# A change to a kernel

A Trainium2 kernel in Tile for eight cores. Each change is traced through the code before it is run; then its result is given, and at the end why.

## The inputs

From the reference program:

~~~python
D_MODEL = 1024
BATCH = 1
SEQ = 128
DEPTH = 2
DEC_BATCH = 1
DEC_SEQ = 1024
PAST_LEN = 256
GRID_W = 64
N_EVEN = (DEPTH + 1) // 2
N_ODD = DEPTH // 2
A_WIDTH = D_MODEL // 2
HEAD_DIM = 64
N_HEADS_A = A_WIDTH // HEAD_DIM
WIN_H_MAX = 8
WIN_W = 16
B_WIDTH = D_MODEL - A_WIDTH
POOL_WINDOWS = (2, 4, 8, 16)
N_POOL = len(POOL_WINDOWS)
POOL_GROUP = B_WIDTH // N_POOL
C_WIDTH = D_MODEL
CONV_K = 31
D_FF = 2816
FFN_CONV_K = 3
N_MOD = 6
Q_BLOCK = 128
EPS = 1e-6
NEG_INF = -1e30
kernel_name = "hybrid_natten_pool_conformer_dit_step"
_drawn_inputs = setup_float32
def setup_float32(seed: int = 0) -> dict:
    key = jax.random.key(0)
    ks = jax.random.split(key, 32)
    f32 = jnp.float32
    def nrm(k, shape, s):
        return jax.random.normal(k, shape, f32) * s
    def gain(k, shape):
        return 1.0 + 0.02 * jax.random.normal(k, shape, f32)
    D = D_MODEL
    return {
        "x_prompt": nrm(ks[0], (BATCH, SEQ, D), 1.0),
        "x_sample": nrm(ks[1], (DEC_BATCH, DEC_SEQ, D), 1.0),
        "cache_k": nrm(ks[2], (DEC_BATCH, N_EVEN, PAST_LEN, N_HEADS_A, HEAD_DIM), 1.0),
        "cache_v": nrm(ks[3], (DEC_BATCH, N_EVEN, PAST_LEN, N_HEADS_A, HEAD_DIM), 1.0),
        "c": nrm(ks[4], (DEC_BATCH, D), 1.0),
        "c_ctx": nrm(ks[5], (D,), 1.0),
        "norm_mix": gain(ks[6], (DEPTH, D)),
        "norm_ffn": gain(ks[7], (DEPTH, D)),
        "w_mod": nrm(ks[8], (DEPTH, D, N_MOD * D), 0.5 * D ** -0.5),
        "b_mod": nrm(ks[9], (DEPTH, N_MOD * D), 0.02),
        "w_in_ab": nrm(ks[10], (N_EVEN, D, 3 * A_WIDTH + B_WIDTH), D ** -0.5),
        "q_gain": gain(ks[11], (N_EVEN, HEAD_DIM)),
        "k_gain": gain(ks[12], (N_EVEN, HEAD_DIM)),
        "rpb": nrm(ks[13], (N_EVEN, N_HEADS_A, 2 * WIN_H_MAX - 1, 2 * WIN_W - 1), 0.1),
        "pool_w": nrm(ks[14], (N_EVEN, N_POOL, POOL_GROUP, POOL_GROUP), POOL_GROUP ** -0.5),
        "pool_scale": gain(ks[15], (N_EVEN, B_WIDTH)),
        "w_out_ab": nrm(ks[16], (N_EVEN, A_WIDTH + B_WIDTH, D), (A_WIDTH + B_WIDTH) ** -0.5),
        "conv_pw1": nrm(ks[17], (N_ODD, D, 2 * C_WIDTH), D ** -0.5),
        "conv_dw": nrm(ks[18], (N_ODD, CONV_K, C_WIDTH), CONV_K ** -0.5),
        "conv_dw_b": nrm(ks[19], (N_ODD, C_WIDTH), 0.02),
        "conv_ln_g": gain(ks[20], (N_ODD, C_WIDTH)),
        "conv_ln_b": nrm(ks[21], (N_ODD, C_WIDTH), 0.02),
        "conv_pw2": nrm(ks[22], (N_ODD, C_WIDTH, D), C_WIDTH ** -0.5),
        "ffn_w_in": nrm(ks[23], (DEPTH, D, 2 * D_FF), D ** -0.5),
        "ffn_conv_w": nrm(ks[24], (DEPTH, FFN_CONV_K, 2 * D_FF), FFN_CONV_K ** -0.5),
        "ffn_conv_b": nrm(ks[25], (DEPTH, 2 * D_FF), 0.02),
        "ffn_w_out": nrm(ks[26], (DEPTH, D_FF, D), D_FF ** -0.5),
    }
def setup_float32(seed=0):
    import zlib
    import numpy as np
    out = dict(_drawn_inputs(seed))
    spreads = {}
    factors = {'cache_k': 16.342,
     'cache_v': 14.204,
     'norm_mix': 2.806,
     'norm_ffn': 6.423,
     'q_gain': 8.0,
     'k_gain': 9.862,
     'rpb': 64.0,
     'pool_scale': 8.0,
     'conv_dw_b': 24.15,
     'conv_ln_g': 200.0,
     'conv_ln_b': 191.179,
     'ffn_conv_b': 7.008}
    for name, (base, spread) in spreads.items():
        noise = np.random.default_rng([zlib.crc32(name.encode()), seed]).standard_normal(out[name].shape)
        drawn = base * np.exp(spread * noise) if base else spread * noise
        out[name] = __import__('jax').numpy.asarray(drawn.astype(out[name].dtype))
    for name, factor in factors.items():
        out[name] = (out[name] * factor).astype(out[name].dtype)
    return out
def setup_inputs():
    return {k: jnp.asarray(v).astype(jnp.bfloat16) for k, v in setup_float32(0).items()}
~~~

## The kernel

This version passes the check below. Parts that the changes do not touch are left out, as marked.

~~~python
import contextlib
import ml_dtypes
import numpy as np
from concourse import bass, mybir
from concourse.expressions import smax, smin
BF = mybir.dt.bfloat16
F32 = mybir.dt.float32
A = mybir.AluOpType
AF = mybir.ActivationFunctionType
ET = mybir.EngineType
G = [list(range(8))]
EPS = 1e-6
NEG = -1e30
W = 148
WI = 146
# ... lines 16 to 31 left out
def band_tables():
    tab = np.zeros((4, 128, 6, 128), np.float32)
    def window(n, w):
        m = np.zeros((n, n), np.float64)
        for t in range(n):
            lo = min(max(t - w // 2, 0), n - 1)
            hi = min(max(t - w // 2 + w - 1, 0), n - 1)
# ... lines 39 to 79 left out
def kernel(tc, ins, outs):
# ... lines 81 to 93 left out
    def dep(inst, name, sync=True):
        cls = mybir.DependencyClass.Sync if sync else mybir.DependencyClass.NoSync
        tc.add_manual_dep(inst, name, mybir.DependencyInfo(cls, mybir.DependencyReason.DATA), reason="order")
    with contextlib.ExitStack() as es:
        P1 = es.enter_context(tc.sbuf_pool(name="persist", bufs=1))
        RING = es.enter_context(tc.sbuf_pool(name="ring", bufs=21))
        WK = es.enter_context(tc.sbuf_pool(name="work", bufs=3))
        psum = {}
        def psum_phase(name, **bufs):
# ... lines 103 to 105 left out
            pool = psum["es"].enter_context(tc.psum_pool(name=name, bufs=8, reuse_waits="tile"))
            psum["pool"] = pool
            psum["bufs"] = bufs
        def mm(shape, dt=F32, tag="mm"):
            return psum["pool"].tile(shape, dt, tag=tag, name=tag, bufs=psum["bufs"][tag])
        def P(shape, dt, name, tag=None):
            return P1.tile(shape, dt, name=name, tag=tag or name)
# ... lines 113 to 117 left out
        gates = []
# ... lines 119 to 133 left out
        def kchunk(src2d, c0, k0=0, nk=8):
            def f(t):
                cols = slice(c0, c0 + 256) if isinstance(c0, int) else bass.ds(c0, 256)
                v = src2d[k0 * 128 : (k0 + nk) * 128, cols].rearrange("(k p) n -> p k n", p=128)
                yield t[:, 0:nk, :], v
            return wload(f)
        def mchunk(l, c0, parts=1):
# ... lines 141 to 146 left out
        def rowset(name, n):
            t = P([n, 128], BF, "row_" + name)
            state = [0]
            def add(eng, key, ap2d):
# ... lines 151 to 189 left out
        ident = cb[:, 0:128]
# ... lines 191 to 233 left out
        def warm(n, cols=512):
            p = mm([128, 512], tag="mm" if "mm" in psum["bufs"] else "op")
            for _ in range(n):
                nc.tensor.matmul(p[:, 0:cols], ones128, ones[:, 0:cols], start=True, stop=True)
        warm(8)
        pars = {}
        def transpose_rows(name, t):
            n = t.shape[0]
            p = mm([128, n], BF, tag="mm" if "mm" in psum["bufs"] else "tp")
            nc.tensor.transpose(p[:], t[:], ident[0:n, 0:n])
# ... lines 244 to 246 left out
        def pcol(key, i=0, n=1):
            name, r = rows[key]
            return pars[name][:, r + i : r + i + n]
        sc = P([128, 2], BF, "sc")
        ce = P([128, 2], F32, "ce")
        snd1 = P([128, 8, 2, WI], BF, "snd1", tag="snd1")
# ... lines 253 to 257 left out
        nc.vector.tensor_scalar(out=ce[:], in0=cc_[:], scalar1=-1.0, scalar2=40.0, op0=A.mult, op1=A.min)
        nc.scalar.activation(ce[:], ce[:], AF.Exp)
        nc.scalar.activation(ce[:], ce[:], AF.Ln, bias=one[:])
        nc.scalar.activation(ce[:], ce[:], AF.Exp, scale=-1.0)
# ... lines 262 to 264 left out
        nc.vector.tensor_tensor(out=sc[:], in0=ce[:], in1=cc_[:], op=A.mult)
        def modmm(ps, i0, t, n=16):
# ... lines 267 to 274 left out
        def modsum(dst, every, bias, between=lambda: None):
            n = dst.shape[1]
            nc.vector.tensor_reduce(
                out=dst.rearrange("p j t -> p (j t)"),
                in_=every[:].rearrange("p r j t -> p (j t) r"),
                axis=mybir.AxisListType.X,
                op=A.add,
            )
            between()
            nc.vector.tensor_tensor(out=dst, in0=dst, in1=bias.unsqueeze(2).broadcast_to([128, n, 2]), op=A.add)
        def coll(dst, src, **kw):
            with tc.collective(replica_groups=G, shared_outs=[dst], sems=1) as cc:
                inc = cc.remote_dma_broadcast_einops(dst, src, remote_sem=cc.sems[0], **kw)
                cc.wait_inc(cc.sems[0], inc, acquire=[dst])
        def gather(dst, src, pat):
            coll(dst[:], src[:], repeat=pat)
        def a2a(dst, src):
            coll(dst[:], src[:], rearrange="R p S f -> S p R f")
        mod = [P([128, 48, 2], F32, "mod0"), P([128, 48, 2], F32, "mod1")]
        def winc(part):
            return [kchunk(ins["w_in_ab"][0], part * 512 + c * 256) for c in range(2)]
        psm = mm([128, 16, 2])
# ... lines 297 to 301 left out
        gather(every0, mine0, "R p j t -> S p R j t")
        x0 = P([128, 8, W], F32, "x0", tag="xa")
        xps = [mm([128, 2, W]) for _ in range(4)]
# ... lines 305 to 314 left out
        sqs = [WK.tile([128, 2, W], BF, tag="sq2", name="sq2", bufs=4) for _ in range(4)]
        for squares, copies in (((0, 1), ()), ((), (2, 3)), ((2, 3), ()), ((), (0, 1))):
            for k2 in squares:
                nc.scalar.activation(sqs[k2][:], xps[k2][:], AF.Square, scale=1.0 / 32)
# ... lines 319 to 321 left out
        ssn = mm([128, W])
        for i in range(8):
            nc.tensor.matmul(ssn[:], ones128, sqs[i // 2][:, i % 2, :], start=(i == 0), stop=(i == 7))
        def rsq(dst, src, e=eps):
            n = src.shape[-1]
            t = WK.tile([128, 296], F32, tag="lnv", name="lnv", bufs=2)
            tv = t[:, 0:n]
            nc.scalar.activation(tv, src, AF.Ln, bias=e[:])
            return nc.scalar.activation(dst, tv, AF.Exp, scale=-0.5)
# ... lines 331 to 333 left out
        xr = P([128, 8, W], F32, "xr0", tag="xA")
        def xnorm(k2, eng):
            eng.tensor_tensor(
                out=xr[:, 2 * k2 : 2 * k2 + 2, :],
                in0=x0[:, 2 * k2 : 2 * k2 + 2, :],
                in1=rs0[:].unsqueeze(1).broadcast_to([128, 2, W]),
                op=A.mult,
# ... lines 341 to 347 stand in the diff
        modsum(mod[0][:, 0:16, :], every0, pcol("b_mod0", 0, 16), lambda: xnorm(1, nc.vector))
        xnorm(2, nc.vector)
        def mod_scale(l, chunk, gname, name):
            t = P([128, 8, 2], F32, name)
            g = pcol(gname, 8 * l, 8).unsqueeze(2).broadcast_to([128, 8, 2])
            nc.vector.scalar_tensor_tensor(
                out=t[:], in0=mod[l][:, 8 * chunk : 8 * chunk + 8, :], scalar=1.0, in1=g, op0=A.add, op1=A.mult
# ... lines 355 to 362 left out
        cx = slice(130, 147)
        h0f = P([128, 8, 17], F32, "h0f")
        nc.vector.tensor_tensor(out=h0f[:], in0=xr[:, :, cx], in1=ctx_bc(A0, 0), op=A.mult)
        nc.vector.tensor_tensor(out=h0[:, :, cx], in0=h0f[:], in1=ctx_bc(mod[0], 0), op=A.add)
        hc_w = nc.gpsimd.tensor_tensor(out=hf[:, :, cx], in0=h0f[:], in1=ctx_bc(mod[0], 0), op=A.add)
        for t, src in (
# ... lines 369 to 371 left out
        ):
            dep(nc.gpsimd.dma_start(out=t[:], in_=src).ins, hc_w.ins.name)
        sx = slice(1, 130)
        for k in range(8):
            a_, b_ = A0[:, k, 0:1], mod[0][:, k, 0:1]
            if k % 2:
                nc.scalar.activation(h0[:, k, sx], xr[:, k, sx], AF.Identity, bias=b_, scale=a_)
            else:
                nc.vector.tensor_scalar(out=h0[:, k, sx], in0=xr[:, k, sx], scalar1=a_, scalar2=b_, op0=A.mult, op1=A.add)
        for k in range(8):
            a_, b_ = A0[:, k, 0:1], mod[0][:, k, 0:1]
            if k in (1, 4, 7):
                nc.scalar.activation(hf[:, k, sx], xr[:, k, sx], AF.Identity, bias=b_, scale=a_)
            else:
                e = nc.gpsimd if k in (2, 5) else nc.vector
                e.tensor_scalar(out=hf[:, k, sx], in0=xr[:, k, sx], scalar1=a_, scalar2=b_, op0=A.mult, op1=A.add)
            nc.vector.tensor_tensor(out=h0l[:, k, 1:147], in0=hf[:, k, 1:147], in1=h0[:, k, 1:147], op=A.subtract)
        rcv1 = P([128, 8, 2, WI], BF, "rcv1", tag="rcv1")
        sndv = P([128, 8, WI], BF, "sndv")
        rcvv = P([128, 8, WI], BF, "rcvv")
        rcv2 = P([128, 8, W], BF, "rcv2", tag="rcv2")
        kvall = P([128, 8, 128], BF, "kvall")
        everyb = P([128, 8, 32, 2], F32, "everyb", tag="Bf")
        qg = P([128, 1], F32, "qg")
        kg = P([128, 1], F32, "kg")
        def proj(chunks, hs, mids=None):
            ps = [mm([128, 2, WI]) for _ in range(2)]
# ... lines 399 to 414 left out
        def head_sq(ps):
            sq = WK.tile([128, 2, WI], BF, tag="qsq", name="qsq", bufs=4)
            nc.scalar.activation(sq[:], ps[:], AF.Square)
            return sq
        def head_scale(sq):
            s2 = mm([128, 2 * WI])
            nc.tensor.matmul(s2[:], blk, sq[:].rearrange("p j w -> p (j w)"), start=True, stop=True)
            rr = WK.tile([128, 2, WI], F32, tag="qr", name="qr", bufs=3)
# ... lines 423 to 425 left out
        def slots(t, pair, e, a):
            v = t[:, 4 * pair : 4 * pair + 4].rearrange("p (t e) a w -> p t e a w", e=2)
            return v[:, :, e, a, :]
        def vslots(pair, e):
            return sndv[:, 4 * pair : 4 * pair + 4, :].rearrange("p (t e) w -> p t e w", e=2)[:, :, e, :]
        def k_out(pair, ps, rr):
            for e in range(2):
                o = 64 * e
                w = nc.vector.scalar_tensor_tensor(
                    out=slots(snd1, pair, e, 1)[0:64],
# ... lines 436 to 438 left out
                    op0=A.mult,
                    op1=A.mult,
                )
            return w
        qf = [WK.tile([128, 2, WI], F32, tag="qf", name="qf", bufs=2) for _ in range(2)]
        def q_scale(pair, ps, rr):
            nc.vector.scalar_tensor_tensor(out=qf[pair][:], in0=ps[:], scalar=qg[:], in1=rr[:], op0=A.mult, op1=A.mult)
        def q_hi(pair, copy):
            for e in range(2):
                o = 64 * e
                copy[e](slots(snd1, pair, e, 0)[o : o + 64], qf[pair][o : o + 64])
        def q_lo(pair):
            for e in range(2):
                o, u = 64 * e, 64 - 64 * e
                w = nc.vector.tensor_tensor(
                    out=slots(snd1, pair, e, 0)[u : u + 64],
                    in0=qf[pair][o : o + 64],
                    in1=slots(snd1, pair, e, 0)[o : o + 64],
                    op=A.subtract,
                )
            return w
        def one(w, hs, mids=None):
            ps = mm([128, 2, WI])
# ... lines 462 to 482 left out
        nc.vector.tensor_scalar(out=qg[:], in0=pcol("q_gain"), scalar1=1.0, scalar2=None, op0=A.mult)
        nc.vector.tensor_scalar(out=kg[:], in0=pcol("k_gain"), scalar1=8.0, scalar2=None, op0=A.mult)
        def k_fin():
            krr = [head_scale(q) for q in ksq]
            for pair in range(2):
# ... lines 488 to 494 stand in the diff
        q1 = one(winq[1], (h0, h0l), {5: [lambda: q_fin(0, q0, q0sq)]})
        q1sq = head_sq(q1)
        snd_w = []
        def bias_tables():
            for j0, n in ((0, 8), (8, 7)):
                pm = mm([128, 8, 64])
                nc.tensor.matmul(pm[:, 0:n, :], flip, mraw[:, j0 : j0 + n, :], start=True, stop=False)
                nc.tensor.matmul(
                    pm[:, 0:n, :], ident, vneg_t.unsqueeze(1).broadcast_to([128, n, 64]), start=False, stop=True
                )
                for e in range(2):
                    h0_, h1_ = 64 * e, 64 * e + 64
                    copy = nc.scalar.copy if e else nc.vector.tensor_copy
                    copy(mbig[h0_:h1_, j0 + e : j0 + e + n, :], pm[h0_:h1_, 0:n, :])
            nc.gpsimd.tensor_copy(mint[0:64, 0:8, :], mbig[0:64, 3:11, :])
            nc.gpsimd.tensor_copy(mint[64:128, 1:9, :], mbig[64:128, 4:12, :])
            p = mm([128, 2, 128], BF)
            for t in range(2):
                nc.tensor.transpose(p[:, t, :], kc_raw[:, t].rearrange("p e d -> p (e d)"), ident)
            nc.scalar.copy(kch[:], p[:])
        cB = es.enter_context(contextlib.ExitStack())
        cc = cB.enter_context(
            tc.collective(
                replica_groups=G, shared_outs=[rcv1[:], rcvv[:], everyb[:], kvall[:], rcv2[:]], sems=4
            )
        )
        vps = proj(winv, (h0,), {2: [lambda: snd_w.append(q_fin(1, q1, q1sq))]})
        inc = cc.remote_dma_broadcast_einops(
            rcv1[:].rearrange("p r a f -> p r (a f)"),
            snd1[:].rearrange("p r a f -> p r (a f)"),
            remote_sem=cc.sems[0],
            rearrange="R p S f -> S p R f",
# ... lines 527 to 533 stand in the diff
                copy = nc.scalar.copy if e else nc.vector.tensor_copy
                copy(vslots(pair, e)[64:128], ps[64 * e : 64 * e + 64])
        pps = proj(winp, (h0,))
        pts = []
        for pair, ps in enumerate(pps):
# ... lines 539 to 544 stand in the diff
                nc.tensor.matmul(p2[:, j, :], poolw[:, 2 * pair + j, :], pt[:, j, :], start=True, stop=True)
            for j in range(2):
                t = 2 * pair + j
                for e in range(2):
                    o = 64 * e
                    dst, src, sc_ = vslots(pair, e)[0:64, j, :], p2[o : o + 64, j, :], pcol("pool_scale", t)[o : o + 64]
                    if pair:
# ... lines 552 to 562 stand in the diff
        woutc = []
        def woutchunk(c0):
            def f(t):
                v = ins["w_out_ab"][0, :, c0 : c0 + 256].rearrange("(w k p) n -> w p k n", w=2, p=64)
                yield t[0:64, :, :], v[0]
                yield t[64:128, :, :], v[1]
            return wload(f)
        for c in range(4):
            woutc.append(woutchunk(c * 256))
        for r0, r1 in ((0, 4), (4, 8)):
            nc.vector.tensor_copy(rcv1[64:128, r0:r1, 1, :], rcv1[0:64, r0:r1, 1, :])
        kk = rcv1[:, :, 1, :]
        qc = P([128, 8, 16], BF, "qc")
        kc = P([64, 8, 16], BF, "kc")
        vp = P([128, 8, 16], BF, "vp")
        nc.gpsimd.tensor_copy(qc[:], rcv1[:, :, 0, 130:146])
        nc.gpsimd.tensor_copy(kc[:], rcv1[0:64, :, 1, 130:146])
        nc.gpsimd.tensor_copy(vp[:], rcvv[:, :, 130:146])
        snd2 = P([128, 8, W], BF, "snd2", tag="snd2")
        for c0, c1 in ((0, 1), (129, 131), (147, 148)):
            nc.vector.memset(snd2[:, :, c0:c1], 0.0)
        vt = P([128, 9, 192], BF, "vt", tag="gt")
        nc.gpsimd.memset(vt[:, :, 128:192], 1.0)
        def blk_info(c):
            if c == 8:
                return None, 0, 0, 0, 128
            s0 = min(max(2 * c - 4, 0), 8) // 2
            interior = 2 <= c <= 5
            nk = 576 if interior else 512
            j0 = 0 if interior else 2 * s0 - 2 * c + 7
            return interior, s0, nk, j0, nk + 256
        def scores(c):
            interior, s0, nk, jb, tot = blk_info(c)
            sp = mm([128, 1024], tag="big")
# ... lines 597 to 602 left out
            q = rcv1[:, c, 0, 0:128]
            nc.tensor.matmul(sp[:, 0:512], ident, btab[:, jb : jb + 8, :], start=True, stop=False)
            nc.tensor.matmul(sp[:, 0:512], q, kk[:, s0 : s0 + 4, 0:128], start=False, stop=True)
            if interior:
                nc.tensor.matmul(sp[:, 512:576], ident, btab[:, 8, :], start=True, stop=False)
                nc.tensor.matmul(sp[:, 512:576], q, kk[:, s0 + 4, 0:64], start=False, stop=True)
            nc.tensor.matmul(sp[:, nk:tot], q, kch[:].rearrange("p t n -> p (t n)"), start=True, stop=True)
            return sp
        def rowmax(c, sp):
            nmx = WK.tile([128, 1], F32, tag="nmx", name="nmx")
            nc.vector.tensor_reduce(
                out=nmx[:], in_=sp[:, 0 : blk_info(c)[4]], axis=mybir.AxisListType.X, op=A.max, negate=True
            )
            return nmx
        def expo(c, sp, nmx):
            tot = blk_info(c)[4]
            pe = WK.tile([128, 832], BF, tag="pe", name="pe")
            nc.scalar.activation(pe[:, 0:tot], sp[:, 0:tot], AF.Exp, bias=nmx[:])
            return pe
        def pieces(c):
            interior, s0, nk, jb, tot = blk_info(c)
            if c == 8:
                return [(0, 128, vt[:, 8, 64:192])]
            out = [(i * 128, 128, vt[:, s0 + i, 64:192]) for i in range(4)]
            out += [(nk + 128 * t, 128, vcr[:, t, :]) for t in range(2)]
            if interior:
                out.append((512, 64, vt[0:64, s0 + 4, 64:192]))
            return out
        def transposes(c, pe):
            pc = pieces(c)
            n = len(pc)
            tp = mm([128, 7, 128], BF, "tp")
            for i, (o, m, _) in enumerate(pc):
                nc.tensor.transpose(tp[:, i, :], pe[:, o : o + 128], ident)
            return tp, n
        def spread(a, copy):
            tp, n = a
            pT = WK.tile([128, 7, 128], BF, tag="pT", name="pT", bufs=3)
            copy(pT[:, 0:n, :], tp[:, 0:n, :])
            return pT
        def weighted(c, pT, op):
            pc = pieces(c)
            for i, (o, m, v) in enumerate(pc):
                nc.tensor.matmul(op, v, pT[0:m, i, :], start=(i == 0), stop=(i == len(pc) - 1))
        def finish(op, dst):
            k = op.shape[1]
            ln = WK.tile([128, 2, 128], F32, tag="dln", name="dln", bufs=2)
            nc.scalar.activation(ln[64:128, 0:k], op[64:128], AF.Ln)
            den = WK.tile([64, 2, 128], F32, tag="den", name="den", bufs=2)
            nc.scalar.activation(den[:, 0:k], ln[64:128, 0:k], AF.Exp, scale=-1.0)
            o, r = op[0:64], den[:, 0:k]
            if dst.shape[-1] == 16:
                o = o.rearrange("p k (r c) -> p (k r) c", c=16)
                r = r.rearrange("p k (r c) -> p (k r) c", c=16)
            return nc.vector.tensor_tensor(out=dst, in0=o, in1=r, op=A.mult)
        def pooled(b0, b1, p):
            for b in range(b0, b1):
                if b == 8:
                    terms = [(8, 5)]
                elif b == 0:
                    terms = [(0, 3), (1, 2)]
                elif b == 7:
# ... lines 665 to 667 left out
                for i, (sb, bt) in enumerate(terms):
                    nc.tensor.matmul(
                        p[:, b - b0, :], vt[:, sb, 0:64], band[:, bt, :], start=(i == 0), stop=(i == len(terms) - 1)
                    )
        def values(c0, c1, copy):
            p = mm([128, 4, 128], BF, "tp")
            for b in range(c0, c1):
                src = rcvv[:, b, 0:128] if b < 8 else vp[:].rearrange("p r c -> p (r c)")
                nc.tensor.transpose(p[:, b - c0, :], src, ident)
            copy(vt[:, c0:c1, 0:128], p[:, 0 : c1 - c0, :])
        kvo = P([128, 128], BF, "kvo")
        sp, nm, pe_, pT, op = {}, {}, {}, {}, {}
        warm(2)
# ... lines 681 to 685 left out
        psb = mm([128, 32, 2], tag="op")
        modmm(psb, 0, wmb[0])
        for i in range(9):
# ... lines 689 to 691 left out
            tp = transposes(i, pe_[i])
            if i + 1 < 9:
                pe_[i + 1] = expo(i + 1, sp[i + 1], nm[i + 1])
            pT[i] = spread(tp, nc.scalar.copy if i in (1, 4, 7) else nc.vector.tensor_copy)
            if i == 0:
                values(0, 4, nc.vector.tensor_copy)
            if i == 1:
                values(4, 8, nc.scalar.copy)
            if i == 1:
# ... lines 701 to 719 stand in the diff
            for c in (i - 1,) if i < 8 else (7, 8):
                if c < 0:
                    continue
                if c % 2 == 0:
                    op[c // 2] = mm([128, 2, 128], tag="op")
# ... lines 725 to 727 left out
                if c == 8:
                    finish(op[4][:, 0:1, :], snd2[0:64, :, 131:147])
                elif c % 2:
                    finish(op[c // 2][:], snd2[0:64, c - 1 : c + 1, 1:129])
                if i == 8 and c == 7:
# ... lines 733 to 738 stand in the diff
            w = [
                nc.vector.tensor_copy(t[:, 1:8, 130:131], t[:, 0:7, 146:147]),
                nc.vector.tensor_copy(t[:, 0:7, 147:148], t[:, 1:8, 131:132]),
                nc.vector.tensor_copy(t[:, 0:7, 129:130], t[:, 1:8, 1:2]),
# ... lines 743 to 758 stand in the diff
        transpose_rows("c", rowc)
        fcw = []
        for l in range(2):
            ft = P([128, 176], F32, f"fcw{l}")
            p0 = mm([128, 176], BF)
            nc.tensor.transpose(p0[:, 0:128], fct[l][0][:], ident)
            nc.tensor.transpose(p0[:, 128:176], fct[l][1][:], ident[0:48, 0:48])
            nc.scalar.copy(ft[:], p0[:])
            fcw.append(ft)
        warm(4)
        modsum(mod[0][:, 16:48, :], everyb, pcol("b_mod0", 16, 32))
        A0f = mod_scale(0, 4, "norm_ffn", "A0f")
        class Norm:
            def __init__(self, Asc, l, bchunk, lo, hi, masked, name):
                self.A, self.lo, self.hi, self.n = Asc, lo, hi, hi - lo
                self.l, self.bc, self.masked, self.name = l, bchunk, masked, name
                self.Bf = P([128, 8, W], F32, "Bf_" + name, tag="Bf")
                for ty, s0, s1 in SEGS:
                    s0, s1 = max(s0, lo), min(s1, hi)
                    nc.gpsimd.tensor_copy(
                        self.Bf[:, :, s0:s1],
                        mod[l][:, 8 * bchunk : 8 * bchunk + 8, ty : ty + 1].broadcast_to([128, 8, s1 - s0]),
                    )
                if masked:
                    for i, c in enumerate(EDGES):
                        nc.gpsimd.tensor_scalar(
# ... lines 785 to 788 left out
                            op0=A.mult,
                        )
                self.xA = P([128, 8, W], F32, "xA_" + name, tag="xA")
                self.ss = None
                self.sq = []
            def feed(self, x, k):
                lo, hi, n = self.lo, self.hi, self.n
                if self.ss is None:
                    self.ss = mm([128, W])
                    if self.masked:
                        nc.tensor.matmul(self.ss[:, 0:n], ones[0:1, 0:128], emask[0:1, lo:hi], start=True, stop=False)
                sq = WK.tile([128, W], BF, tag="sqn", name="sqn", bufs=4)
# ... lines 801 to 819 stand in the diff
                    k, sq = self.sq.pop(0)
                    nc.tensor.matmul(
                        self.ss[:, 0 : self.n], ones128, sq[:, 0 : self.n],
                        start=(k == 0 and not self.masked), stop=(k == 7),
                    )
            def finish(self):
                lo, hi, n = self.lo, self.hi, self.n
# ... lines 827 to 830 left out
                for k0, k1 in ((0, 1), (1, 2), (6, 8), (2, 4), (4, 6)):
                    e = nc.gpsimd if k0 == 6 else nc.vector
                    sl = slice(k0, k1)
                    e.tensor_tensor(
                        out=self.xA[:, sl, lo:hi],
                        in0=self.xA[:, sl, lo:hi],
                        in1=rs[:, 0:n].unsqueeze(1).broadcast_to([128, k1 - k0, n]),
                        op=A.mult,
                    )
                    w = e.tensor_tensor(
                        out=h[:, sl, lo:hi], in0=self.xA[:, sl, lo:hi], in1=self.Bf[:, sl, lo:hi], op=A.add
                    )
                    if k0 == 6:
                        self.pool_w = w
                warm(6)
                return h
        def residual(dst, x, ps, m, l, chunk, plo, phi):
            for ty, s0, s1 in SEGS:
                s0, s1 = max(s0, plo), min(s1, phi)
                w = nc.vector.scalar_tensor_tensor(
                    out=dst[:, m, s0:s1],
                    in0=ps[:, s0 - plo : s1 - plo],
                    scalar=mod[l][:, 8 * chunk + m, ty : ty + 1],
                    in1=x[:, m, s0:s1],
                    op0=A.mult,
                    op1=A.add,
                )
            return w
        def group_mm(tiles, h, lo, hi, outer):
            ps = [mm([128, hi - lo]) for _ in tiles]
# ... lines 861 to 863 left out
            for k, i in order:
                w, c = tiles[i]
                nc.tensor.matmul(ps[i][:], w[:, k, c : c + 128], h[:, k, lo:hi], start=(k == 0), stop=(k == 7))
            return ps
        n_f0 = Norm(A0f, 0, 3, 0, W, True, "f0")
        x1 = P([128, 8, W], F32, "x1", tag="xb")
        for m in range(8):
            (ps,) = group_mm([(woutc[m // 2], (m % 2) * 128)], rcv2, 0, W, False)
            x1_w = residual(x1, x0, ps, m, 0, 2, 0, W)
            n_f0.feed(x1, m)
            n_f0.stat(2)
        def ffn(l, h, name, after, pre=()):
            pre = list(pre)
            fw = fcw[l]
            table(SILU, after)
            gt = P([128, 22, WI], BF, "gt_" + name, tag="gt")
            def gate_tile(mt, pa, pg):
# ... lines 881 to 887 stand in the diff
                    nc.vector.scalar_tensor_tensor(
                        out=t[:], in0=ps[:, 0:146], scalar=fw[:, ch : ch + 1], in1=t[:], op0=A.mult, op1=A.add
                    )
                    nc.vector.scalar_tensor_tensor(
# ... lines 892 to 898 stand in the diff
                return i
            for j in range(11):
                wa = pre.pop(0) if pre else kchunk(ins["ffn_w_in"][l], j * 256)
                wg = pre.pop(0) if pre else kchunk(ins["ffn_w_in"][l], 2816 + j * 256)
                if j == 0:
# ... lines 904 to 911 left out
            for mc in range(4):
                ws = [kchunk(ins["ffn_w_out"][l], mc * 256, kb, min(8, 22 - kb)) for kb in (0, 8, 16)]
                for sub in range(2):
                    ps = mm([128, WI])
# ... lines 916 to 918 left out
                            ws[k // 8][:, k % 8, sub * 128 : sub * 128 + 128],
                            gt[:, k, :],
                            start=(k == 0),
                            stop=(k == 21),
                        )
# ... lines 924 to 935 stand in the diff
        )
        cc.wait_inc(cc.sems[0], inc, acquire=[every1[:]])
        modsum(mod[1][:], every1, pcol("b_mod1", 0, 48))
        A1m = mod_scale(1, 1, "norm_mix", "A1m")
        A1f = mod_scale(1, 4, "norm_ffn", "A1f")
        n_m1 = Norm(A1m, 1, 0, 1, 147, False, "m1")
        wp = P([128, 4, 8], F32, "wp")
        wp_w = nc.gpsimd.memset(wp[:], 0.0)
        dep(wp_w.ins, n_f0.pool_w.ins.name)
# ... lines 945 to 953 stand in the diff
            out=dg[:],
            in0=i4.unsqueeze(1).broadcast_to([128, 32, 32]),
# ... lines 956 to 963 stand in the diff
        for m, ps in ffn(0, h, "f0", n_f0.last, pre0):
            x2_w = residual(x2, x1, ps, m, 0, 5, 1, 147)
            n_m1.feed(x2, m)
            n_m1.stat(1)
            if m == 2:
                for i in range(2):
                    w = nc.sync.dma_start(out=outs[2 + i][0, 0], in_=kvall[:, :, 64 * i : 64 * i + 64])
                    dep(w.ins, x2_w.ins.name)
        for i, c in enumerate((1, 128, 131, 146)):
            nc.vector.tensor_copy(snd3[:, :, 146 + i : 147 + i], x2[:, :, c : c + 1])
        wa1, wg1 = [], []
        for c in range(4):
            wa1.append(kchunk(ins["conv_pw1"][0], c * 256))
            wg1.append(kchunk(ins["conv_pw1"][0], 1024 + c * 256))
        h1 = n_m1.finish()
        table(SILU, n_m1.last)
        def glu(m, pa, pg):
            th = WK.tile([128, WI], F32, tag="th", name="th", bufs=2)
            t = nc.scalar.activation(th[:], pg[:], AF.Tanh, scale=0.5)
            return t, nc.vector.scalar_tensor_tensor(
                out=snd3[:, m, 0:146], in0=th[:], scalar=1.0, in1=pa[:], op0=A.add, op1=A.mult
            )
        ps = group_mm([(wa1[0], 0), (wg1[0], 0), (wa1[0], 128), (wg1[0], 128)], h1, 1, 147, True)
        glu(0, ps[0], ps[1])
        glu(1, ps[2], ps[3])
        for m in range(2, 8):
            o = (m % 2) * 128
            ps = group_mm([(wa1[m // 2], o), (wg1[m // 2], o)], h1, 1, 147, False)
            t_w, g_w = glu(m, ps[0], ps[1])
        table(LNEXP, t_w)
# ... lines 994 to 1019 stand in the diff
                (CB, 128, snd4[:, :, 131:147]),
            )[part]
            ps = mm([128, n])
            for i in range(8):
                for g in range(4):
                    nc.tensor.matmul(
                        ps[32 * g : 32 * g + 32, :],
                        dg[:, 8 * g + i, :],
                        Bg[:, g, t0 + 4 * i : t0 + 4 * i + n],
                        start=(i == 0),
# ... lines 1030 to 1043 stand in the diff
        halos(snd4)
        inc = cc.remote_dma_broadcast_einops(rcv4[:], snd4[:], remote_sem=cc.sems[2], rearrange="R p S f -> S p R f")
        cc.wait_inc(cc.sems[2], inc, acquire=[rcv4[:]])
        cC.close()
        warm(12)
        n_f1 = Norm(A1f, 1, 3, 0, W, True, "f1")
        for i, c in enumerate(EDGES):
            nc.gpsimd.tensor_copy(x2[:, :, c : c + 1], rcv4[:, :, 148 + i : 149 + i])
        mu = mm([128, W])
        for k in range(8):
            nc.tensor.matmul(mu[:], ones128, rcv4[:, k, 0:148], start=(k == 0), stop=(k == 7))
        mus = P([128, W], F32, "mus")
        nc.scalar.activation(mus[:], mu[:], AF.Copy, scale=1.0 / 1024)
        cen = P([128, 8, W], F32, "cen", tag="Bg")
        var = mm([128, W])
        for k2 in range(4):
            kk2 = slice(2 * k2, 2 * k2 + 2)
            e = nc.gpsimd if k2 == 3 else nc.vector
            e.tensor_tensor(
                out=cen[:, kk2, :],
                in0=rcv4[:, kk2, 0:148],
                in1=mus[:].unsqueeze(1).broadcast_to([128, 2, W]),
                op=A.subtract,
            )
            sq = WK.tile([128, 2, W], BF, tag="sq2", name="sq2", bufs=4)
            nc.scalar.activation(sq[:], cen[:, kk2, :], AF.Square, scale=1.0 / 32)
            for j in range(2):
                nc.tensor.matmul(var[:], ones128, sq[:, j, :], start=(k2 + j == 0), stop=(k2 + j == 4))
        warm(8)
# ... lines 1073 to 1076 left out
        for k2 in range(4):
            kk2 = slice(2 * k2, 2 * k2 + 2)
            nc.vector.tensor_tensor(
# ... lines 1080 to 1082 left out
                op=A.mult,
            )
            for k in (2 * k2, 2 * k2 + 1):
                last = nc.scalar.activation(
                    hc[:, k, :], cen[:, k, :], AF.Silu, bias=pcol("ln_b", k), scale=pcol("ln_g", k)
# ... lines 1088 to 1097 left out
        xo = P([128, 8, W], BF, "xo", tag="rcv2")
        xoc = P([128, 8, 16], BF, "xoc")
        chunks = {1: (0, 2), 3: (2, 4), 5: (4, 6), 6: (6, 7), 7: (7, 8)}
        alls, allc = {}, {}
        fours = P([32, 4, 8, 128], BF, "allc", tag="Bg")
        last_c = P([16, 8, 128], BF, "allc7", tag="snd2")
        for i, (m, tag) in enumerate(((1, "snd1"), (3, "rcv1"), (5, "xA"), (6, "Bf"), (7, "hl"))):
# ... lines 1105 to 1107 left out
        cc = es.enter_context(
            tc.collective(
                replica_groups=G, shared_outs=[t[:] for t in alls.values()] + [fours[:], last_c[:]], sems=5
            )
        )
        def emit(m):
            c0 = max(a for a, b in chunks.values() if a <= m)
            if m == c0:
                emit.s = WK.tile([128, 256], BF, tag="fin_s", name="fin_s", bufs=3)
            o = (m - c0) * 128
            p = mm([128, 128], BF)
            nc.tensor.transpose(p[:], xo[:, m, 1:129], ident)
            nc.scalar.copy(emit.s[:, o : o + 128], p[:])
            if m not in chunks:
                return
            n = m + 1 - c0
            p = mm([128, 128], BF)
            nc.tensor.transpose(p[0 : 16 * n, :], xoc[:, c0 : m + 1, :].rearrange("p m c -> p (m c)"), ident)
            fin_c = WK.tile([32, 128], BF, tag="fin_c", name="fin_c", bufs=3)
            nc.scalar.copy(fin_c[0 : 16 * n, :], p[0 : 16 * n, :])
            sem = cc.sems[list(chunks).index(m)]
            inc = cc.remote_dma_broadcast_einops(
                alls[m][:], emit.s[:, 0 : n * 128], remote_sem=sem, repeat="R p f -> S p R f"
            )
            inc += cc.remote_dma_broadcast_einops(
                allc[m], fin_c[0 : 16 * n, :], remote_sem=sem, repeat="R p f -> S p R f"
            )
            cc.wait_inc(sem, inc, acquire=[alls[m][:], allc[m]])
            f0, f1 = c0 * 128, (m + 1) * 128
            nc.sync.dma_start(out=outs[1][0, :, f0:f1].rearrange("(r p) f -> p r f", p=128), in_=alls[m][:])
            for i in range(n):
                nc.sync.dma_start(
                    out=outs[0][0, :, f0 + i * 128 : f0 + i * 128 + 128].rearrange("(r c) f -> c r f", c=16),
                    in_=allc[m][16 * i : 16 * i + 16],
# ... lines 1142 to 1148 stand in the diff
        psum["es"].close()
~~~

## The check

Each version is built for the chip and then run in the instruction-level simulator with its race detector on. The run must end, and the outputs must be finite and agree with the reference within bounds. A version can fail by a data race, a semaphore race, a deadlock, NaN or inf, wrong values, a read of memory that it has not written, or a refusal by the build. The simulator fills memory that was never written with NaN and refuses most reads of bytes that still belong to an earlier tile. Tile gives a tile its slot at its first write; tiles of one tag take their slots in the order in which the code first writes them, while other ready work may be reordered; a deadlock over slots is found when the kernel is built.

## Change 1, to the kernel above

~~~diff
--- before.py
+++ after.py
@@ -341,7 +341,7 @@
             )
         xnorm(3, nc.gpsimd)
         xnorm(0, nc.vector)
-        warm(6)
+        warm(9)
         band = P([128, 6, 128], BF, "band", tag="dg")
         edge = P([128, 4], F32, "edge")
         emask = P([1, W], BF, "emask")
@@ -488,7 +488,7 @@
                 k_out(pair, kps[pair], krr[pair])
         def q_fin(pair, ps, sq):
             q_scale(pair, ps, head_scale(sq))
-            q_hi(pair, (nc.gpsimd.tensor_copy, nc.scalar.copy))
+            q_hi(pair, (nc.gpsimd.tensor_copy, nc.scalar.copy if pair else nc.gpsimd.tensor_copy))
             return q_lo(pair)
         q0 = one(winq[0], (h0, h0l), {5: [k_fin]})
         q0sq = head_sq(q0)
@@ -527,7 +527,7 @@
         )
         cc.wait_inc(cc.sems[0], inc, acquire=[rcv1[:]])
         wmb = [mchunk(0, 2048)]
-        gates.append(snd_w[-1].ins.name)
+        gates.append(cc.last_trigger.ins.name)
         wmb.append(mchunk(0, 4096))
         for pair, ps in enumerate(vps):
             for e in range(2):
@@ -539,6 +539,7 @@
             pt = WK.tile([128, 2, WI], BF, tag="pt", name="pt", bufs=2)
             (nc.scalar.copy if pair else nc.vector.tensor_copy)(pt[:], ps[:])
             pts.append(pt)
+        bias_tables()
         for pair, pt in enumerate(pts):
             p2 = mm([128, 2, WI])
             for j in range(2):
@@ -552,11 +553,10 @@
                         nc.scalar.activation(dst, src, AF.Identity, scale=sc_)
                     else:
                         v_w = nc.vector.tensor_scalar(out=dst, in0=src, scalar1=sc_, scalar2=None, op0=A.mult)
-        bias_tables()
-        gates.append(v_w.ins.name)
-        inc = cc.remote_dma_broadcast_einops(
+                inc = cc.remote_dma_broadcast_einops(
             rcvv[:], sndv[:], remote_sem=cc.sems[1], rearrange="R p S f -> S p R f"
         )
+        gates.append(cc.last_trigger.ins.name)
         cc.wait_inc(cc.sems[1], inc, acquire=[rcvv[:]])
         wm1 = [mchunk(1, 2048 * j) for j in range(3)]
         psum_phase("psB", tp=2, op=2, big=2)
@@ -701,19 +701,6 @@
                 modmm(psb, 16, wmb[1])
                 mineb = P([128, 32, 2], F32, "mineb")
                 nc.vector.tensor_copy(mineb[:], psb[:])
-            if i == 2:
-                values(8, 9, nc.vector.tensor_copy)
-                p = mm([128, 64], BF, "tp")
-                nc.tensor.transpose(p[:], kc[:].rearrange("p r c -> p (r c)"), ident[0:64, 0:64])
-                nc.scalar.copy(kvo[:, 0:64], p[:])
-                nc.gpsimd.tensor_copy(kvo[:, 64:128], vt[:, 8, 64:128])
-                inc = cc.remote_dma_broadcast_einops(
-                    everyb[:], mineb[:], remote_sem=cc.sems[2], repeat="R p j t -> S p R j t"
-                )
-                inc += cc.remote_dma_broadcast_einops(
-                    kvall[:], kvo[:], remote_sem=cc.sems[2], repeat="R p f -> S p R f"
-                )
-                cc.wait_inc(cc.sems[2], inc, acquire=[everyb[:], kvall[:]])
             if i == 7:
                 pp = [mm([64, 4, 128], tag="big")]
                 pooled(0, 4, pp[0])
@@ -733,6 +720,19 @@
                     pp.append(mm([64, 5, 128], tag="big"))
                     pooled(4, 9, pp[1])
                     nc.scalar.copy(snd2[64:128, :, 131:147], pp[1][:, 4, :].rearrange("p (r c) -> p r c", c=16))
+            if i == 5:
+                values(8, 9, nc.scalar.copy)
+                p = mm([128, 64], BF, "tp")
+                nc.tensor.transpose(p[:], kc[:].rearrange("p r c -> p (r c)"), ident[0:64, 0:64])
+                nc.scalar.copy(kvo[:, 0:64], p[:])
+                nc.gpsimd.tensor_copy(kvo[:, 64:128], vt[:, 8, 64:128])
+                inc = cc.remote_dma_broadcast_einops(
+                    everyb[:], mineb[:], remote_sem=cc.sems[2], repeat="R p j t -> S p R j t"
+                )
+                inc += cc.remote_dma_broadcast_einops(
+                    kvall[:], kvo[:], remote_sem=cc.sems[2], repeat="R p f -> S p R f"
+                )
+                cc.wait_inc(cc.sems[2], inc, acquire=[everyb[:], kvall[:]])
         nc.vector.tensor_copy(snd2[64:128, 4:8, 1:129], pp[1][:, 0:4, :])
         ordered.close()
         def halos(t):
@@ -743,16 +743,18 @@
                 nc.vector.tensor_copy(t[:, 1:8, 0:1], t[:, 0:7, 128:129]),
             ]
             gates.extend(i.ins.name for i in w)
-        pre0 = [kchunk(ins["ffn_w_in"][0], c + 256 * j) for j in range(5) for c in (0, 2816)]
+        pre0 = [kchunk(ins["ffn_w_in"][0], c + 256 * j) for j in range(4) for c in (0, 2816)]
         assert not smalls
         halos(snd2)
         inc = cc.remote_dma_broadcast_einops(rcv2[:], snd2[:], remote_sem=cc.sems[3], rearrange="R p S f -> S p R f")
         cc.wait_inc(cc.sems[3], inc, acquire=[rcv2[:]])
         cB.close()
+        gates.clear()
         gates.append(cc.last_trigger.ins.name)
         psum_phase("psC", mm=8)
         psb1 = mm([128, 48, 2])
         for j in range(3):
+            warm(2)
             modmm(psb1, 16 * j, wm1[j])
         mineb1 = P([128, 48, 2], F32, "mineb1")
         nc.scalar.copy(mineb1[:], psb1[:])
@@ -801,19 +803,11 @@
                 nc.scalar.activation(sq[:, 0:n], x[:, k, lo:hi], AF.Square, scale=1.0 / 32)
                 for ty, s0, s1 in SEGS:
                     s0, s1 = max(s0, lo), min(s1, hi)
-                    if ty == 0 and k % 2:
-                        nc.scalar.activation(
-                            self.xA[:, k, s0:s1], x[:, k, s0:s1], AF.Identity, scale=self.A[:, k, ty : ty + 1]
-                        )
-                        continue
-                    e = nc.gpsimd if ty == 0 else nc.vector
-                    e.tensor_scalar(
-                        out=self.xA[:, k, s0:s1],
-                        in0=x[:, k, s0:s1],
-                        scalar1=self.A[:, k, ty : ty + 1],
-                        scalar2=None,
-                        op0=A.mult,
-                    )
+                    dst, src, a = self.xA[:, k, s0:s1], x[:, k, s0:s1], self.A[:, k, ty : ty + 1]
+                    if ty == (k + 1) % 2:
+                        nc.scalar.activation(dst, src, AF.Identity, scale=a)
+                    else:
+                        nc.gpsimd.tensor_scalar(out=dst, in0=src, scalar1=a, scalar2=None, op0=A.mult)
                 self.sq.append((k, sq))
             def stat(self, keep):
                 while len(self.sq) > keep:
@@ -881,7 +875,7 @@
                 cv = []
                 for half, ps in ((0, pa), (1, pg)):
                     ch = half * 22 + mt
-                    t = WK.tile([128, WI], BF, tag=f"cv{half}", name="cv")
+                    t = WK.tile([128, WI], BF, tag=f"cv{half}", name="cv", bufs=6)
                     nc.scalar.activation(
                         t[:], ps[:, 1:147], AF.Identity, bias=fw[:, 132 + ch : 133 + ch], scale=fw[:, 44 + ch : 45 + ch]
                     )
@@ -892,7 +886,7 @@
                         out=t[:], in0=ps[:, 2:148], scalar=fw[:, 88 + ch : 89 + ch], in1=t[:], op0=A.mult, op1=A.add
                     )
                     cv.append(t)
-                sl = WK.tile([128, WI], BF, tag="sl", name="sl")
+                sl = WK.tile([128, WI], BF, tag="sl", name="sl", bufs=5)
                 i = nc.scalar.activation(sl[:], cv[0][:], AF.Silu)
                 e = nc.vector if mt == 21 else nc.gpsimd
                 e.tensor_tensor(out=gt[:, mt, :], in0=sl[:], in1=cv[1][:], op=A.mult)
@@ -924,12 +918,14 @@
                     yield 2 * mc + sub, ps
         h = n_f0.finish()
         snd3 = P([128, 8, 150], BF, "snd3", tag="snd1")
-        rcv3 = P([128, 8, 150], BF, "rcv3", tag="rcv1")
+        rcv3 = P([128, 8, 22], BF, "rcv3", tag="rcv1")
         rcv4 = P([128, 8, 152], BF, "rcv4", tag="rcv2")
         every1 = P([128, 8, 48, 2], F32, "every1", tag="xs_in")
+        SB, CB = 0, 1056
+        Bg = P([128, 4, 1216], BF, "Bg")
         cC = es.enter_context(contextlib.ExitStack())
         cc = cC.enter_context(
-            tc.collective(replica_groups=G, shared_outs=[every1[:], rcv3[:], rcv4[:]], sems=3)
+            tc.collective(replica_groups=G, shared_outs=[every1[:], rcv3[:], rcv4[:], Bg[:]], sems=3)
         )
         inc = cc.remote_dma_broadcast_einops(
             every1[:], mineb1[:], remote_sem=cc.sems[0], repeat="R p j t -> S p R j t"
@@ -945,9 +941,10 @@
         for g in range(4):
             for s in range(4):
                 n = 8 if s < 3 else 7
+                q = (g + s) % 4
                 src = pcol("dw", 0, 31)[32 * g : 32 * g + 32, s : s + 4 * n - 3 : 4]
                 nc.gpsimd.tensor_scalar(
-                    out=wp[32 * s : 32 * s + 32, g, 0:n], in0=src, scalar1=0.5, scalar2=None, op0=A.mult
+                    out=wp[32 * q : 32 * q + 32, g, 0:n], in0=src, scalar1=0.5, scalar2=None, op0=A.mult
                 )
         dg = P([128, 32, 32], BF, "dg")
         nc.gpsimd.tensor_tensor(
@@ -956,8 +953,6 @@
             in1=wp[:].rearrange("p g i -> p (g i)").unsqueeze(2).broadcast_to([128, 32, 32]),
             op=A.mult,
         )
-        SB, CB = 0, 1056
-        Bg = P([128, 4, 1216], BF, "Bg")
         for c0, c1 in ((0, 15), (1036, CB + 15), (CB + 140, 1216)):
             dep(nc.gpsimd.memset(Bg[:, :, c0:c1], 0.0).ins, wp_w.ins.name, sync=False)
         x2 = P([128, 8, W], F32, "x2", tag="xa")
@@ -994,26 +989,37 @@
         wp2 = [kchunk(ins["conv_pw2"][0], c * 256) for c in range(2)]
         gates.append(g_w.ins.name)
         wp2 += [kchunk(ins["conv_pw2"][0], 512 + c * 256) for c in range(2)]
-        inc = cc.remote_dma_broadcast_einops(rcv3[:], snd3[:], remote_sem=cc.sems[1], rearrange="R p S f -> S p R f")
-        cc.wait_inc(cc.sems[1], inc, acquire=[rcv3[:]])
+        own = [Bg[32 * g : 32 * g + 32, g, SB + 15 : SB + 15 + 1024] for g in range(4)]
+        inc = 0
+        for g in range(4):
+            inc += cc.remote_dma_broadcast_einops(
+                own[g].rearrange("p (r f) -> p r f", r=8),
+                snd3[32 * g : 32 * g + 32, :, 0:128],
+                remote_sem=cc.sems[1],
+                rearrange="R p S f -> S p R f",
+            )
+        inc += cc.remote_dma_broadcast_einops(
+            rcv3[:], snd3[:, :, 128:150], remote_sem=cc.sems[1], rearrange="R p S f -> S p R f"
+        )
+        cc.wait_inc(cc.sems[1], inc, acquire=own + [rcv3[:]])
         warm(9)
         snd4 = P([128, 8, 152], BF, "snd4", tag="snd2")
         for c0, c1 in ((0, 1), (129, 131), (147, 152)):
             nc.vector.memset(snd4[:, :, c0:c1], 0.0)
         engs = (nc.vector.tensor_copy, nc.scalar.copy, nc.vector.tensor_copy, nc.gpsimd.tensor_copy)
         for part in range(3):
+            lo, hi = ((0, 544), (544, 1040), (0, 0))[part]
             for g in range(4):
+                gp = slice(32 * g, 32 * g + 32)
                 for s in range(4):
-                    gp, sp_ = slice(32 * g, 32 * g + 32), slice(32 * s, 32 * s + 32)
+                    q = (g + s) % 4
+                    qp = slice(32 * q, 32 * q + 32)
                     if part == 2:
-                        dst = Bg[sp_, g, CB + 15 - s : CB + 143 - s].rearrange("p (r t) -> p r t", t=16)
-                        src = rcv3[gp, :, 130:146]
-                    else:
-                        r0, r1 = ((0, 5), (5, 8))[part]
-                        o = SB + 15 - s
-                        dst = Bg[sp_, g, o + 128 * r0 : o + 128 * r1].rearrange("p (r t) -> p r t", t=128)
-                        src = rcv3[gp, r0:r1, 0:128]
-                    engs[s](dst, src)
+                        dst = Bg[qp, g, CB + 15 - s : CB + 143 - s].rearrange("p (r t) -> p r t", t=16)
+                        engs[s](dst, rcv3[gp, :, 2:18])
+                    elif s:
+                        a, b = max(lo, 15 - s), min(hi, 1039 - s)
+                        engs[(s + 3 * (g % 2)) % 4](Bg[qp, g, SB + a : SB + b], Bg[gp, g, SB + a + s : SB + b + s])
             t0, n, dst = (
                 (SB, 512, snd4[:, 0:4, 1:129]),
                 (SB + 512, 512, snd4[:, 4:8, 1:129]),
@@ -1030,14 +1036,12 @@
                         stop=(i == 7),
                         tile_position=(0, 32 * g),
                     )
-            nc.vector.tensor_scalar(
-                out=dst,
-                in0=ps[:].rearrange("p (r t) -> p r t", r=dst.shape[1]),
-                scalar1=pcol("dw_b", 0),
-                scalar2=None,
-                op0=A.add,
-            )
-        for i, (c, d) in enumerate(((147, 1), (146, -1), (149, 1), (148, -1))):
+            src = ps[:].rearrange("p (r t) -> p r t", r=dst.shape[1])
+            if part == 1:
+                nc.scalar.activation(dst, src, AF.Identity, bias=pcol("dw_b", 0))
+            else:
+                nc.vector.tensor_scalar(out=dst, in0=src, scalar1=pcol("dw_b", 0), scalar2=None, op0=A.add)
+        for i, (c, d) in enumerate(((19, 1), (18, -1), (21, 1), (20, -1))):
             dst = snd4[:, 1:8, 148 + i : 149 + i] if d == 1 else snd4[:, 0:7, 148 + i : 149 + i]
             src = rcv3[:, 0:7, c : c + 1] if d == 1 else rcv3[:, 1:8, c : c + 1]
             nc.gpsimd.tensor_copy(dst, src)
@@ -1142,7 +1146,7 @@
                 )
         for m, ps in ffn(1, h, "f1", n_f1.last):
             residual(xo, x3, ps, m, 1, 5, 1, 147)
-            nc.gpsimd.tensor_copy(xoc[:, m, :], xo[:, m, 131:147])
+            nc.vector.tensor_copy(xoc[:, m, :], xo[:, m, 131:147])
             if m:
                 emit(m - 1)
         emit(7)
~~~

### Trace

1. Hunks in order.
 - `warm(9)`: three more dummy matmuls into one "mm" tile.
 - `q_hi`: pair 0 copies both halves on gpsimd, SBUF `qf` to `snd1`.
 - Gates: one appended name becomes `cc.last_trigger`.
 - `bias_tables()` moves ahead of the `p2` loop.
 - The `rcvv`/`sndv` send changes indentation, and `gates.append(v_w…)` becomes a last_trigger gate after it.
 - The `everyb`/`kvall` send moves from i == 2 to i == 5, and `values(8, 9)` goes to scalar.
 - `pre0` has 8 chunks; `gates.clear()`; `warm(2)` in the `modmm` loop.
 - `Norm.feed`: the engine split for `xA`.
 - Tags cv0/cv1 get 6 slots, sl gets 5.
 - `rcv3` shrinks to [128, 8, 22]; `Bg` is created earlier and joins shared_outs.
 - `wp` partitions rotate by g.
 - The conv exchange goes into `own` views of `Bg` plus `rcv3`, on sems[1]. The shifted copies come from `Bg`, part 1 is evacuated on scalar, halo columns are 18 to 21.
 - `xoc` copy on vector.

2. `warm(9)`: the matmuls use start=True, stop=True on one tile and nothing reads it. It closes.

3. `q_hi`: `qf[pair]` and `snd1` are both SBUF, so gpsimd is legal. The copy for e = 1 writes partitions 64:128, read by `q_lo` on vector. Tile orders that pair across engines. It closes.

4. `bias_tables()` before `p2`: are PSUM tiles still held? The `pps` tiles are copied to `pt` in the preceding loop, before the call. `pm` and `p` in it are consumed by copies inside it. Its gpsimd copies read `mbig` and write `mint`, both used from SBUF. It closes.

5. The `sndv` send. The enclosing indents are: `for pair, pt in enumerate(pts):` at 8, the second `for j in range(2):` at 12, `t = 2 * pair + j` and `for e in range(2):` at 16, `dst, src, sc_ =` at 20. The new line `inc = cc.remote_dma_broadcast_einops(` stands at 16. Its arguments lie inside parentheses, where indentation has no effect. Is it therefore in the body of the j loop? Yes, after the e loop. It runs for (pair, j) = (0,0), (0,1), (1,0), (1,1), four times. `gates.append` and `cc.wait_inc(cc.sems[1], inc, …)` stand at 8 and run once.

6. What has been written in `sndv` at the first trip? The upper half comes from `copy(vslots(pair, e)[64:128], …)` for both pairs, so partitions 64:128 of all 8 slots are full. The lower half comes only from `dst = vslots(pair, e)[0:64, j, :]`. `vslots(pair, e)` picks slot 4·pair + 2·t + e. At (0,0) slots 0 and 1 are written.
 - First trip: slots 2 to 7 on partitions 0:64 are unwritten, while the send reads `sndv[:]`, all 8 slots and 146 columns.
 - Second trip: slots 0 to 3 are written, 4 to 7 are not.
 - Third trip (1,0): slots 6 and 7 are not.
 - Fourth trip: everything is written.
 `sndv` is `P([128, 8, WI], BF, "sndv")`, with its own tag, and no printed line fills it. Lines 399 to 414 and 462 to 482 are left out, but the printed loops cover every slot exactly, and no printed line gives a reason for a fill. Tile orders a read after the writes that precede it in the code; it cannot make the first send wait for slots written by later trips. So the first send reads 64 partitions × 6 slots of never-written bytes on every schedule.

7. The semaphore of the same four sends: each adds its increments to sems[1], while `inc` holds only the value returned by the fourth. If the wait asks for one send's amount, the first send can meet it. The Trainium skill's page on DMA warns that when transfers in flight share a semaphore, an earlier threshold can be met by the other's increments. The four sends also write the same `rcvv` bytes on each peer, with no `cc.wait_inc` between them. Both faults come at or after the first send, whose source read is already bad.

8. `everyb` at i == 5: `mineb` is written at i == 1. `vt[:, 8]` is filled by `values(8, 9)` at i = 5. The readers `pieces(8)` and `pooled(4, 9)` come at i = 8. `kc` and `vp` are ready long before. It closes.

9. Gates and `pre0`: `wload` is left out, so its use of gates cannot be traced. The ffn pops 8 of its 22 input chunks from `pre0` and loads the rest, since `pre.pop(0) if pre else kchunk(…)` covers the shortage.

10. `Norm.feed`: for each k, one of ty 0 and ty 1 goes to scalar and the other to gpsimd. `x` and `xA` are SBUF. Both segments are still written. It closes. The slot growth is 3 × 320 bytes twice and 2 × 320 bytes, small.

11. `Bg` exchange, indices: `own[g]` is columns 15:1039 on partitions 32g. For s = 1 part 0 copies columns 14:544 from 15:545; part 1 copies 544:1038 from 545:1039. For s = 3 the ranges are 12:544 and 544:1036. Position x holds own[x + s], as before. The matmuls of part 0 read to column 540 and of part 1 to 1052; the gap from 1039 − s is zeroed by the memset from 1036. The `wp` rotation q = (g + s) % 4 matches the `Bg` partitions. `rcv3` columns 2:18 are old 130:146, and 18 to 21 are old 146 to 149.

12. `Bg` exchange, order: the memset `Bg[:, :, 1036:1071]` is written after `tc.collective(… Bg[:])` opens and overlaps `own` in columns 1036 to 1038 of each group's partitions. What orders a peer's write after this core's memset? The only earlier exchange, `every1`, is sent before the memset in the code. If readiness is signalled when the collective opens, nothing does. That point of the builder is not printed. This is a possible data race, much later in the kernel.

13. Scalar evacuation of part 1 reads PSUM and writes SBUF, legal. The `xoc` copy on vector is SBUF to SBUF. Both close.

14. Weighing: the loop-body send of step 6 is certain on every schedule and comes first, at the read of `sndv` slots 2 to 7 on partitions 0:64. The semaphore fault and the overlapping remote writes of step 7 follow from the same line. The `Bg` memset of step 12 is possible and later. The forecast is a read of never-written memory by the first `rcvv` send, with a semaphore race as the nearest alternative if that read were let through.

Verdict before the run: it reads memory that it has not written, or goes out of bounds (chance of passing: 5 in 100).

### Result

The version read memory that it had not written, or went out of bounds.

~~~text
concourse.bass_interp.WorkerFailure: Worker process crashed during simulation: 1 (exit code 1), 5 (exit code 1), 6 (exit code 1), 7 (exit code 1)
Worker 1 raised RuntimeError: Attempt to read data for sbuf tensor sndv_328 (id: 59) accessed memory that's partially uninitialized
(The other workers' errors are in this exception's `raised`, and on stderr.)
~~~

## Trying a fix

Steps 5 and 6 found it: the message's `sndv_328` is the tile `sndv`, read by the first of four sends before its slots 2 to 7 are written on partitions 0:64. The repair supplies one send after both loops, which also removes step 7's uncounted increments.

~~~diff
--- before.py
+++ after.py
@@ -554,5 +554,5 @@
                     else:
                         v_w = nc.vector.tensor_scalar(out=dst, in0=src, scalar1=sc_, scalar2=None, op0=A.mult)
-                inc = cc.remote_dma_broadcast_einops(
+        inc = cc.remote_dma_broadcast_einops(
             rcvv[:], sndv[:], remote_sem=cc.sems[1], rearrange="R p S f -> S p R f"
         )
~~~

At indentation 8 the send follows all the writes of `sndv`, and Tile makes it wait for them. `inc` then counts the only send on `cc.sems[1]`. The patch adds no buffer or slot. What remains is step 12: the memset of `Bg` columns 1036 to 1038 after the collective opens may race with a peer's write into `own`. That possibility, hidden until now, is the main weight against a pass. Chance of passing: 60 in 100.

The patched version failed with a data race.

~~~text
concourse.bass_interp.WorkerRaceCondition: Worker process crashed during simulation: 1 (exit code 1), 2 (exit code 1), 3 (exit code 1), 4 (exit code 1), 5 (exit code 1), 6 (exit code 1), 7 (exit code 1), 8 (exit code 1)
Worker 1 raised bass_rust.RaceCondition: Multi-core race on Bg_1269: prior op issued by core 0, current op issued by core 7 (detected on core 0)
WRITE(Bg_1269) without proper synchronization with prior op WRITE(Bg_1269) which is core 0 Pool instruction #59, but this WRITE is only synchronized with core 0 Pool instructions through #56.
Prior Instruction I-1305 :  PL Memset out=[dt.bfloat16@Bg_1269_set+1036:[[4864, 128], [1216, 4], [1, 35]]] mode=Const constant=0  layer=timed_kernel
[cut]
~~~

### A second try, on top of the first

The first fault is gone and the race of step 12, which it hid, now shows. Core 0's Pool memset, I-1305, starts at `Bg` column 1036 and covers 35 columns; core 7's write is ordered only after Pool instruction #56, while the memset is #59. `own[g]` ends at 15 + 1024 = 1039, so core 7's last 128 columns, 911 to 1038, meet the memset in 1036 to 1038. The memset is coded after `tc.collective` opens with `Bg[:]` among its shared outputs; change 1 set this off. The message is cut after the prior instruction. A repair must put the zeroes before the collective's readiness. Starting at 1039 instead would leave unwritten columns in the other partition groups. All three memsets move together, their Pool order now tied to `n_f0.pool_w`, since `wp_w` comes later.

~~~diff
--- before.py
+++ after.py
@@ -924,4 +924,6 @@
         SB, CB = 0, 1056
         Bg = P([128, 4, 1216], BF, "Bg")
+        for c0, c1 in ((0, 15), (1036, CB + 15), (CB + 140, 1216)):
+            dep(nc.gpsimd.memset(Bg[:, :, c0:c1], 0.0).ins, n_f0.pool_w.ins.name, sync=False)
         cC = es.enter_context(contextlib.ExitStack())
         cc = cC.enter_context(
@@ -954,6 +956,4 @@
             op=A.mult,
         )
-        for c0, c1 in ((0, 15), (1036, CB + 15), (CB + 140, 1216)):
-            dep(nc.gpsimd.memset(Bg[:, :, c0:c1], 0.0).ins, wp_w.ins.name, sync=False)
         x2 = P([128, 8, W], F32, "x2", tag="xa")
         for m, ps in ffn(0, h, "f0", n_f0.last, pre0):
~~~

The memsets are now earlier accesses of a shared output, so this core's readiness should follow them and a peer's write should follow that readiness. The zeroes still reach every partition group before the shifted copies and matmuls. No space is added, and `n_f0.pool_w` needs nothing from this collective, so no cycle forms. The remaining risk is another fault in the later `Bg` exchange, or readiness that does not cover the memset. Chance of passing: 80 in 100.

The patched version passed the check.

The passing run confirms both repairs together: one `rcvv` send, and zeroes in `Bg` ahead of the collective; the patched version was not run on a chip. It cures both faults. The three memsets now stand before `tc.collective`, so they give up their place after `wp_w`. Only the memset from column 1036 overlaps `own`. The second try's "must" is too strict: the run shows only that zeroes put there mend the race. The hunks of change 1 were not tested singly.

## Why change 1 failed

The check refuses a read of never-written memory, as its description says, and Tile makes a read wait only for writes that come before it in the code. Before the change the `rcvv` send stood after both loops, so all of `sndv` was filled first.

The second fault rests on another rule: a peer's write into a shared output is ordered after what this core did before it gave readiness, but not after later work, unless an exchange sent behind that work is awaited by the peer before its write; and `cc.wait_inc` holds only later accesses. A local write coded after the collective opens can lie outside both. Before the change the exchange landed in `rcv3` and `Bg` was no shared output, so its memsets met local accesses alone, which Tile orders.

The four sends would likely harm a chip too (not run). Each send adds 2 per sender, 16 per receiver (32 if the destination is Shared), so four give 64 (or 128). `cc.wait_inc` announces only the last returned `inc`. Readers of `rcvv` can be released by early sends that carried stale bytes, and the Trainium skill's DMA page says DMAs sharing an engine are not ordered in their writes and that transfers sharing a semaphore can meet a threshold early.

The trace in hindsight. Steps 5 and 6 decided the first result, and they hold. Step 7's overwritten `inc` and repeated writes into `rcvv` come from the same line and left with it.

Step 12's doubt proved real: once the send was mended, the race showed on the very memset that the step had named. The message gives that memset's 35 columns and is cut before the range of the peer's write; the overlap in 1036 to 1038 follows from the code. The step left open when readiness is given, which is not printed; the runs bear out that the memset was not ordered before the peer's write, and that it is once it stands before `tc.collective(`. Step 14 was right to place this fault later. Step 9 rested on left-out `wload`, and steps 4 and 10 partly on left-out tables and `SEGS`.

To carry over. When a change moves or re-indents a send next to the loops that fill its source, count how often it runs and which slots of the source are written at the first run. Check too whether `inc` is summed or overwritten. When a buffer becomes a shared output, look for local writes to it between the opening of the collective and the wait, and compare their columns and partitions with what the peers write.
